# A change to a kernel

A Trainium2 kernel in Tile. Each change is traced through the code before it is run; then its result is given, and at the end why.

## The inputs

From the reference program:

~~~python
D_MODEL = 2048
BATCH = 1
SEQ = 256
DEPTH = 2
N_MIXERS = 3
ROPE_THETA = 500000.0
ROPE_FRACTION = 4
Q_BLOCK = 128
NORM_EPS = 1e-6
ADA_CHUNKS = 6
FFN_HIDDEN = -(-8 * D_MODEL // (3 * 256)) * 256
DA_HEADS = D_MODEL // 128
DA_QK_DIM = 64
DA_V_DIM = 2 * DA_QK_DIM
DA_Q_COLS = DA_HEADS * 2 * DA_QK_DIM
DA_IN = 2 * DA_Q_COLS + DA_HEADS * DA_V_DIM
SSD_INNER = 2 * D_MODEL
SSD_HEAD_DIM = 64
SSD_HEADS = SSD_INNER // SSD_HEAD_DIM
SSD_GROUPS = 8
SSD_HPG = SSD_HEADS // SSD_GROUPS
SSD_STATE = 128
SSD_CONV = 4
SSD_CHUNK = 128
SSD_CONV_DIM = SSD_INNER + 2 * SSD_GROUPS * SSD_STATE
SSD_IN = SSD_INNER + SSD_CONV_DIM + SSD_HEADS
SA_HEADS = D_MODEL // 128
SA_KV_HEADS = 4
SA_HEAD_DIM = 128
SA_REP = SA_HEADS // SA_KV_HEADS
IDX_HEADS = 16
IDX_DIM = 64
TOPK_MAX = 256
SA_IN = SA_HEADS * SA_HEAD_DIM + 2 * SA_KV_HEADS * SA_HEAD_DIM + IDX_HEADS * IDX_DIM + IDX_DIM + IDX_HEADS
kernel_name = 'hybrid_diffattn_ssd_dsa_block'
~~~

The reference program's inputs, by name, type and shape:

~~~text
x: float32 [1, 256, 2048]
c: float32 [1, 2048]
positions: int32 [1, 256]
norm1_g: float32 [2, 2048]
norm2_g: float32 [2, 2048]
ada_w: float32 [2, 2048, 12288]
ada_b: float32 [2, 12288]
ffn_w_gate_up: float32 [2, 2048, 11264]
ffn_w_down: float32 [2, 5632, 2048]
da_w_in: float32 [1, 2048, 6144]
da_w_out: float32 [1, 2048, 2048]
da_q_norm_g: float32 [1, 64]
da_k_norm_g: float32 [1, 64]
da_lambda_q1: float32 [1, 64]
da_lambda_k1: float32 [1, 64]
da_lambda_q2: float32 [1, 64]
da_lambda_k2: float32 [1, 64]
da_subln_g: float32 [1, 128]
ssd_w_in: float32 [1, 2048, 10304]
ssd_conv_w: float32 [1, 4, 6144]
ssd_conv_b: float32 [1, 6144]
ssd_dt_bias: float32 [1, 64]
ssd_a_log: float32 [1, 64]
ssd_d_skip: float32 [1, 64]
ssd_norm_g: float32 [1, 4096]
ssd_w_out: float32 [1, 4096, 2048]
sa_w_in: float32 [0, 2048, 4176]
sa_w_out: float32 [0, 2048, 2048]
sa_q_norm_g: float32 [0, 128]
sa_k_norm_g: float32 [0, 128]
sa_idx_k_norm_g: float32 [0, 64]
~~~

## The kernel

This version passes the check below. Parts that the changes do not touch are left out, as marked.

~~~python
import math
from collections import deque
from contextlib import ExitStack
import concourse.bass as bass
import concourse.tile as tile
from concourse import mybir
from concourse.bass_isa import ReduceOp
from concourse.masks import make_identity
from concourse._compat import with_exitstack
F32 = mybir.dt.float32
F32R = mybir.dt.float32r
BF16 = mybir.dt.bfloat16
# ... lines 13 to 17 left out
PSUM = bass.MemoryType.PSUM
D = 2048
T = 256
F = 5632
EPS = 1e-6
# ... lines 23 to 36 left out
METER = 10000.0
# ... lines 38 to 42 left out
def unit_blocks(w, rows, chunks):
# ... lines 44 to 46 left out
    for col, n in chunks:
        b = w[:, col:col + n].reshape(k // rows, rows // 128, 128, n)
        parts.append(np.ascontiguousarray(b.transpose(0, 2, 1, 3)).reshape(-1))
    return np.concatenate(parts)
class Units:
    def __init__(self, flat, k, rows, chunks, offset=0):
        self.flat, self.k, self.rows = flat, k, rows
        self.at = {}
        for col, n in chunks:
            self.at[col] = (offset, n)
            offset += k * n
        self.end = offset
    def unit(self, row, col, n):
        o, width = self.at[col]
        assert n == width and row % self.rows == 0
        a = self.rows // 128
        return bass.AP(tensor=self.flat.tensor, offset=self.flat.offset + o + row * n,
# ... lines 64 to 73 left out
def block_kernel(ctx: ExitStack, tc: tile.TileContext, x, x_t, columns_in, ssd_columns, da_columns, c, ada_w,
# ... lines 75 to 77 left out
    ada_head = Units(ada_w, D, 512, chunks_of(512, 256))
    ada_first = Units(ada_w, D, 256, [(512 * i, 512) for i in range(1, 8)], ada_head.end)
    ada_rows, o = {}, ada_first.end
    for l in range(2):
        for v in range(2 - 2 * l, 6):
            ada_rows[l, v] = Units(ada_w, D, 128, chunks_of(D, 1024), o)
            o = ada_rows[l, v].end
    ffn_gu = [Units(ffn_gu, D, 256, chunks_of(2 * F), l * 2 * D * F) for l in range(2)]
    ffn_dn = [Units(ffn_dn, F, 256, chunks_of(D), l * D * F) for l in range(2)]
    da_in, da_out = Units(da_in, D, 256, chunks_of(3 * D)), Units(da_out, D, 256, chunks_of(D))
    ssd_in, ssd_out = Units(ssd_in, D, 256, SSD_CHUNKS), Units(ssd_out, 2 * D, 256, chunks_of(D))
    pe, act, dve, pool, sp = nc.tensor, nc.scalar, nc.vector, nc.gpsimd, nc.sync
    load = {"pe": 0.0, "dve": 0.0, "dma": 0.0}
    class Metered:
        def __init__(self, engine, key, cost):
            self.engine, self.key, self.cost = engine, key, cost
        def __getattr__(self, name):
            fn = getattr(self.engine, name)
            def issue(dst, *a, **k):
                load[self.key] += self.cost(dst, a, k)
                return fn(dst, *a, **k)
# ... lines 99 to 106 left out
    const = ctx.enter_context(tc.tile_pool(name="const", bufs=1))
# ... lines 108 to 112 left out
    sm = ctx.enter_context(tc.tile_pool(name="sm", bufs=16))
    psum = ctx.enter_context(tc.tile_pool(name="psum", bufs=4, space=PSUM))
    ctx.enter_context(tc.manual_schedule())
    def bank(tag):
        return psum.tile([128, 512], F32, tag=tag, name=tag, bufs={"mm": 4, "wk": 3, "po": 1}[tag])
    def tmp(name="tmp"):
        return t2.tile([128, 512], F32, tag="t2", name=name)
    def small(n, name="sm"):
        return sm.tile([128, 8], F32, tag="sm", name=name)[:, :n]
    def bcast(ap1, n):
        return bass.AP(tensor=ap1.tensor, offset=ap1.offset, ap=[[0, 128], [1, n]])
    fifo = deque()
    lagging = []
    waiting = {"u": 0, "a": 0}
# ... lines 127 to 129 left out
    ada = {"rate": 0.0, "acc": 0.0}
    free = {"wk": 3, "po": 1, "epi": EPI, "e0": 3, "e1": 1, "on": 1}
# ... lines 132 to 135 left out
    def give(what, n=1):
# ... lines 137 to 142 left out
    def step_all():
# ... lines 144 to 148 left out
        if pending and gap["n"] <= 0 and pending[0][0]():
            _, g, n = pending.popleft()
# ... lines 151 to 153 left out
    def room():
        if not ada.get("metered"):
            return True
        if max(load["dve"] + 1200.0 * len(ripe), load["dma"]) > load["pe"] + ada["metered"]:
            return False
        return True
    def tick():
# ... lines 161 to 164 left out
        ada["acc"] = min(ada["acc"] + ada["rate"], 4.0)
        for k in ("dve", "dma"):
            load[k] = max(load[k], load["pe"] - 4000.0)
        while ada["acc"] >= 1.0 and len(jobs) > ada.get("floor", 0) and room():
            jobs.popleft()()
            ada["acc"] -= 1.0
        if not jobs:
            ada["acc"] = 0.0
# ... lines 173 to 186 left out
    def pop():
        kind, fn = fifo.popleft()
        if kind == "c":
            fn()
            return
        if waiting["u"] <= 1:
            low_parts()
        done = fn()
# ... lines 195 to 197 left out
    def flush():
        low_parts()
        while fifo:
            pop()
    def call(fn):
        fifo.append(("c", fn))
    def split_unit(w, row, col, n, p=wp, at=slice(0, 2)):
        raw = rawp.tile([128, 2, 512], F32, tag="raw", name="raw")
        load["dma"] += 730.0 * (at.stop - at.start)
        sp.dma_start(raw[:, at, :n], w.unit(row, col, n)[:, at, :])
        wh = p.tile([128, 2, 512], F32R, tag="wh", name="wh", bufs=W_BUFS)
        wl = p.tile([128, 2, 512], F32R, tag="wl", name="wl", bufs=W_BUFS)
        act.copy(wh[:, at, :n], raw[:, at, :n])
        low_parts()
        lagging.append(lambda: dve.tensor_tensor(wl[:, at, :n], raw[:, at, :n], wh[:, at, :n].bitcast(F32),
                                                 op=ALU.subtract))
        return wh, wl
    def low_parts():
        while lagging:
            lagging.pop(0)()
    def push_unit(w, row, col, n, mm, at=slice(0, 2)):
        while waiting["u"] >= limit["u"]:
            pop()
        u = split_unit(w, row, col, n, at=at)
        waiting["u"] += 1
        fifo.append(("u", lambda: mm(u)))
    def push_raw(w, row, col, fn, ring, n=512):
        while waiting["a"] >= limit["a"]:
            pop()
        raw = ring.tile([128, 1024 // n, n], F32, tag="araw", name="araw", bufs=A_BUFS)
        load["dma"] += 1460.0
        sp.dma_start(raw, w.unit(row, col, n))
        waiting["a"] += 1
        fifo.append(("a", lambda: fn(raw)))
    def products(ps, hl, half, w, n, first, last, tiles=(0, 1)):
# ... lines 233 to 239 left out
    def feature_products(bk, hl, half, w, n, first, last):
        h, l = hl
        wh, wl = w
        for a in range(2):
            k = 2 * half + a
            for v, m in ((wh, h), (wh, l), (wl, h)):
                for f in range(n // 128):
                    o = (f % 2) * 256
                    pe.matmul(bk()[f // 2][:, o:o + 256], v[:, a, f * 128:(f + 1) * 128],
                              m[:, k, :], start=first and a == 0 and v is wh and m is h and f % 2 == 0,
                              stop=last and a == 1 and v is wl, skip_group_check=True)
    class Banks:
# ... lines 252 to 254 left out
        def __call__(self):
            if self.b is None:
                self.b = [bank(t) for t in self.tags]
# ... lines 258 to 264 left out
    def push_k4(bk, hq, w, row, col, n, first, last, keep=False, between=None):
# ... lines 266 to 277 left out
            push_unit(w, row + half * 256, col, n, lambda u, half=half: run(u, half))
            if between and half == 0:
                between()
        if keep:
            low_parts()
    def act_tiles():
        return (actp.tile([128, 4, 256], F32R, tag="ah", name="ah"),
                actp.tile([128, 4, 256], F32R, tag="al", name="al"))
    def blocks(hl):
        return [tuple(t[:, :, b * 128:(b + 1) * 128] for t in hl) for b in range(2)]
    def split_act(parts):
        h, l = act_tiles()
        for at, src in parts:
            act.copy(at(h), src)
            dve.tensor_tensor(at(l), src, at(h).bitcast(F32), op=ALU.subtract)
        return blocks((h, l))
    def halfwords(src, p):
        h = p.tile([128, 2, 512], U16, tag="halfwords", name="halfwords", bufs=4)
        act.copy(h, src.bitcast(U16).rearrange("p (f e) -> p e f", e=2))
        return h
    def turn(h, p):
        t = p.tile([128, 8, 128], U16, tag="turned", name="turned", bufs=4)
        sp.dma_start_transpose(t, h.rearrange("p e f -> p (e f)"))
        return t
    def words(dst, t):
        act.copy(dst.bitcast(U16).rearrange("p k (t e) -> p k t e", e=2),
                 t.rearrange("p (e k) t -> p k t e", e=2))
# ... lines 305 to 311 stand in the diff
    act.activation(cT, cols[:, 0:16], AF.Silu)
    xt = [const.tile([128, D], F32, name=f"x_{b}") for b in range(2)]
    xq = [[xt[b][:, q * 512:(q + 1) * 512] for q in range(4)] for b in range(2)]
    ones = const.tile([128, 1], F32, name="ones")
    dve.memset(ones, 1.0)
    neghalf = const.tile([128, 16], F32, name="neghalf")
    pool.memset(neghalf, -0.5)
    c32 = const.tile([128, 1], F32, name="c32")
    pool.memset(c32, 1.0 / 32.0)
    n1c = [gcols[:, 0:16], gcols[:, 16:32]]
    n2c = [gcols[:, 32:48], gcols[:, 48:64]]
    b_cols = {(l, v): bias_cols[l][:, 16 * i:16 * i + 16] for l in range(2) for i, v in enumerate((0, 1, 3, 4))}
    subc = const.tile([128, 1], F32, name="subc")
    def rstd_of(ss, n, count, name, v=None):
        v = small(n, name) if v is None else v
        pool.tensor_scalar(v, ss, 1.0 / count, EPS, op0=ALU.mult, op1=ALU.add)
        pool.tensor_tensor(v, v, neghalf[:, :n], op=ALU.pow)
        return v
    ssq = [[const.tile([128, 4], F32, name=f"ssq_{l}_{b}") for b in range(2)] for l in range(2)]
    def square_sum(src, dst):
# ... lines 332 to 347 stand in the diff
        def unit(hf, j, i):
            def run():
                if not (i or j):
                    st[hf] = finish(hf)
                raw = rawp.tile([128, 2, 512], F32, tag="raw", name="raw")
                rv = raw.rearrange("p a n -> p (a n)")
                load["dma"] += 1460.0
                sp.dma_start(rv, ada_rows[layer, vec].unit((8 * hf + j) * 128, i * 1024, 1024)[:, 0, :])
                def use():
                    t, done = st[hf]
                    dst = (part1 if i else t)[:, j:j + 1]
                    dve.scalar_tensor_tensor(rv, rv, 1.0, c_rows[i], op0=ALU.mult, op1=ALU.mult, accum_out=dst)
                    if i and j == 7:
                        dve.tensor_tensor(t, t, part1, op=ALU.add)
                        done()
                ripe.append([RIPE, use])
            return run
        for hf in halves:
            for j in range(8):
                for i in range(2):
                    jobs.append(unit(hf, j, i))
    known = set()
    def fin_column(nm, key, bias, g=None):
        whole = mods[nm, key] = const.tile([128, 16], F32, name=f"{nm}{key}")
        def begin(hf):
            sl = slice(8 * hf, 8 * hf + 8)
            t = whole[:, sl]
            def done():
                dve.tensor_tensor(t, t, bias[:, sl], op=ALU.add)
                if g is not None:
                    dve.scalar_tensor_tensor(t, t, 1.0, g[:, sl], op0=ALU.add, op1=ALU.mult)
                known.add((nm, key, hf))
            return t, done
        return begin
    gate_cols = const.tile([128, 32], F32, name="gate_cols")
    pool.memset(gate_cols, 0.0)
    gate_dram = tc.dram_tile([2, 8, 128], F32, name="gate_row")
    def fin_gate(key):
        n = ("m0", "f0", "m1", "f1").index(key)
        def begin(hf):
            t = gate_cols[:, 8 * hf:8 * hf + 8]
            def steps():
                b = small(8, "gate_bias")
                o = 209 + 16 * n + 8 * hf
                sp.dma_start(b, columns_in[:, o:o + 8])
                yield
                dve.tensor_tensor(t, t, b, op=ALU.add)
                rows = tmp("grows")[:, 0:32]
                dve.transpose(rows, gate_cols)
                yield
                for q in range(4):
                    o = 32 * q + 8 * hf
                    sp.dma_start(gate_dram[hf][:, 32 * q:32 * q + 32], rows[o:o + 8, :])
                for _ in range(3):
                    yield
                if ("G", key) not in mods:
                    mods["G", key] = rowp.tile([128, D], F32, tag="gate", name="gate")
                sp.dma_start(mods["G", key][:, hf * 1024:(hf + 1) * 1024],
                             bcast(gate_dram[hf].rearrange("k p -> (k p)"), 1024))
                known.add(("G", key, hf))
            return t, lambda: start(steps())
        return begin
    def start(gen):
        if next(gen, StopIteration) is not StopIteration:
            active.append(gen)
        return gen
    class Norm:
        def __init__(self, par, S, Tm):
            self.par, self.S, self.Tm = par, S, Tm
            self.ps, self.r = {}, {}
            self.h, self.whole = {}, {}
        def rstd(self, b):
            s = small(1, "ssum")
            dve.tensor_reduce(s, ssq[self.par][b], axis=AX.X, op=ALU.add)
            self.r[b] = rstd_of(s, 1, D, "rstd")
        def scaled(self, b, q, on_dve=False):
            xn = tmp("xn")
            if on_dve:
                dve.tensor_scalar(xn, xq[b][q], self.r[b], None, op0=ALU.mult)
            else:
                act.mul(xn, xq[b][q], self.r[b])
            return xn
        def transposes(self, b, q, xn, tag="wk"):
            ps = bank(tag)
            for i in range(4):
                pe.transpose(ps[:, i * 128:(i + 1) * 128], xn[:, i * 128:(i + 1) * 128], ident)
            self.ps[b, q] = ps
        def finish(self, b, q, on_act=False, later=False):
            ps = self.ps.pop((b, q))
            hm = tmp("hm")
# ... lines 438 to 441 left out
            hm3 = hm.rearrange("p (k t) -> p k t", k=4)
# ... lines 443 to 451 left out
            for a in range(2):
                k2 = slice(2 * a, 2 * a + 2)
                act.copy(h[:, k2, :], hm3[:, k2, :])
# ... lines 455 to 474 left out
    def cross(end, norm, w, col, n, bk, leave):
        resid, xs = end["resid"], end["xs"]
        def first(b, q, halves=(0, 1)):
# ... lines 478 to 507 left out
        norm.transposes(1, 1, xn[1], "po")
# ... lines 509 to 514 left out
        low_parts()
# ... lines 516 to 524 left out
        norm.transposes(1, 3, xn3[1], "po")
        norm.push_q(3, w, col, n, bk)
        norm.finish(0, 3)
        low_parts()
        norm.finish(1, 3, True)
    def cross_half(end, norm, w, col, n, bk, leave, ncol, nbk, collect):
        resid, xs = end["resid"], end["xs"]
        def first(b, q, halves=(0, 1)):
# ... lines 533 to 560 left out
        norm.transposes(1, 1, xn[1], "po")
# ... lines 562 to 565 left out
        low_parts()
# ... lines 567 to 571 left out
        low_parts()
    def late_norm(norm, key):
        while not all((v, key, 1) in known for v in "ST"):
# ... lines 575 to 586 left out
    def residual(ps, b, ch, gate, par, final=False):
        t = tmp("res")
        dve.tensor_tensor(t, ps, gate[:, ch * 512:(ch + 1) * 512], op=ALU.mult)
        dve.tensor_tensor(xq[b][ch], xq[b][ch], t, op=ALU.add)
        if final:
            q = sp if ch == 3 else pool
# ... lines 593 to 595 left out
    def residuals(bk, ch, key, par, final=False, blocks=(0, 1)):
        while ("G", key, ch // 2) not in known:
            step_all()
        for b in blocks:
            residual(bk()[b], b, ch, mods["G", key], par, final)
# ... lines 601 to 604 left out
    first = phs.enter_context(tc.tile_pool(name="first", bufs=1))
    held = {}
    def open_dp():
        phs.close()
        held["dp"] = pha.enter_context(tc.tile_pool(name="dp", bufs=1))
# ... lines 610 to 616 left out
    def small_loads():
        sp.dma_start(da_cols, da_columns[:, 0:36])
        sp.dma_start(lv, da_columns[:, 36:292].rearrange("p (i d) -> p i d", i=4))
    ls = dc.tile([128, 2], F32, name="ls")
    def rotary_tables():
# ... lines 622 to 626 left out
        lm = tmp("lm")[:, :128].rearrange("p (i d) -> p i d", i=2)
# ... lines 628 to 686 left out
    S0 = const.tile([128, 16], F32, name="S0")
    T0 = const.tile([128, 16], F32, name="T0")
    norm_a = Norm(0, S0, T0)
    granules = [(0,), (1,)] + [(2 * g, 2 * g + 1) for g in range(1, 8)]
    last_granule = len(granules) - 1
    def push_mods(g, item):
        st = {}
        nk = len(granules[g])
        sl = slice(granules[g][0], granules[g][0] + nk)
        def products_of(tiles):
            for k, w in tiles:
                t = k % 4
                pe.matmul(st["ps"][32 * t:32 * t + 32, :256 * nk], cT32[:, k, :], w, start=(k < 4), stop=(k >= 12),
                          tile_position=(0, 32 * t), skip_group_check=True)
        def use(raw, u):
            if u == 0:
                st["ps"] = bank(("po", "wk")[g % 2])
            if nk == 1:
                products_of([(4 * u + t, raw[:, t, :]) for t in range(4)])
            elif u % 2 == 0:
                st["raw"] = raw
            else:
                products_of([(2 * u - 2 + t, (st["raw"], raw)[t // 2][:, t % 2, :]) for t in range(4)])
            if u == 4 * nk - 1:
                st["sb"] = tmp("adasb")
                act.copy(st["sb"][:, :256 * nk], st["ps"][:, :256 * nk])
        def finish():
# ... lines 714 to 719 stand in the diff
        for u in range(4 * nk):
            item(u)
            if nk == 1:
                push_raw(ada_head, u * 512, g * 256, lambda raw, u=u: use(raw, u), first, 256)
            else:
                push_raw(ada_first, u * 256, (g - 1) * 512, lambda raw, u=u: use(raw, u), first)
        return finish
    def x_feature(k):
        return xt[k // 8][:, (k % 8) * 256:(k % 8 + 1) * 256]
# ... lines 729 to 752 stand in the diff
        ps = held["rps"] = bank("wk")
        for b in range(2):
            o = slice(b * 128, b * 128 + 128)
            pe.matmul(ps[:, o], held["r"][:, o], ident, start=True, stop=True)
        scale_tiles(0, 1)
    def scale_tiles(k, n):
        v = x_quarter(k // 4)[:, (k % 4) * 256:(k % 4 + n) * 256].rearrange("p (k t) -> p k t", k=n)
        dve.tensor_tensor(v, v, held["rps"][:, None, 0:256].to_broadcast([128, n, 256]), op=ALU.mult)
    def norm_granule(g):
        nk, k0 = len(granules[g]), granules[g][0]
        q, o = k0 // 4, slice(k0 % 4, k0 % 4 + nk)
        if q not in norm_a.whole:
            norm_a.whole[q] = act_tiles()
            norm_a.h[q] = blocks(norm_a.whole[q])
        h, l = norm_a.whole[q]
# ... lines 768 to 774 stand in the diff
    keys = [(0, 0), (0, 1), (0, 2), (1, 0), (1, 1), (1, 2), (2, 0), (2, 1), (2, 2), (3, 0), (3, 1), (3, 2)]
    n_early = N_EARLY
    part = {}
    ready = {}
    def epilogue(nm, dst, n, src):
        A, Bt = tabs[nm]
        yield from take("epi")
        sqs = []
        for b in range(2):
            sq = tmp("sq")
            act.activation(sq, src[b], AF.Square)
            sqs.append(sq)
        yield
        rs = []
        for b in range(2):
            ss = small(8, "qss")
            dve.tensor_reduce(ss, sqs[b].rearrange("p (g d) -> p g d", d=64), axis=AX.X, op=ALU.add)
            if nm == "q":
                rs.append(rstd_of(ss, 8, 64, "rq", dc.tile([128, 8], F32, name=f"rq{n}_{b}")))
            else:
                rs.append(rstd_of(ss, 8, 64, "qr"))
        if nm == "q":
            rq[keys[n][0]] = [r.rearrange("p (h c) -> p c h", c=2) for r in rs]
        yield
        if nm == "k":
            yield
        q3 = [src[b].rearrange("p (g d) -> p g d", d=64) for b in range(2)]
# ... lines 802 to 805 left out
        for b in range(2):
            rt = held["dp"].tile([128, 8, 16], F32, tag="rt", name="rt", bufs=2)
# ... lines 808 to 818 left out
        for b in range(2):
            yield from take("wk")
            ps = bank("wk")
# ... lines 822 to 829 left out
    def complete(n, src, in_psum):
# ... lines 831 to 834 left out
        if in_psum and n in (6, 7):
# ... lines 836 to 838 left out
            for b in range(2):
                act.copy(tiles[b], src[b])
            src = tiles
        elif in_psum:
            while ahead():
                step_all()
            if i < 2:
                tiles = []
                for b in range(2):
                    t = held["dp"].tile([128, 512], F32, tag="qn", name="qn", bufs=2)
                    act.copy(t, src[b])
                    tiles.append(t)
                src = tiles
        def steps(src=src):
            while ahead():
                yield
            if i == 2:
                v = held["dp"].tile([128, 2, 512], F32, tag="v", name="v", bufs=2)
                for b in range(2):
                    act.copy(v[:, b, :], src[b])
                ready[n] = v
            else:
                dst = held["dp"].tile([128, 4, 256], F32, tag=f"{nm}T", name=f"{nm}T", bufs=2)
# ... lines 862 to 868 left out
    def attend(hg, qb, heads):
# ... lines 870 to 873 left out
        sc = [bank("wk"), bank("wk")]
        s3 = [t.rearrange("p (h k) -> p h k", k=nk) for t in sc]
        for cc in range(2):
            pe.matmul(s3[cc][:, :, nk - 128:], identb, negm[:, None, :].to_broadcast([128, nh, 128]), start=True,
                      stop=False, skip_group_check=True)
        for i, h in enumerate(heads):
            for cc in range(2):
                r = slice(64 * cc, 64 * cc + 64)
                pe.matmul(s3[cc][:, i, :], qT[r, h, qb * 128:(qb + 1) * 128], kT[r, h, :nk], start=False,
                          stop=True, skip_group_check=True)
        yield from take("e0")
        yield from take("e1")
        if heads[0] == 0:
            r0s[hg, qb] = small(4, "r0")
        yield
        mx, sums = small(8, "mx"), small(8, "sums")
        e = []
        rqs = rq[hg][qb][:, :, heads[0]:heads[0] + nh]
        for cc in range(2):
            m, n = mx[:, 4 * cc:4 * cc + nh], sums[:, 4 * cc:4 * cc + nh]
            dve.tensor_reduce(m, s3[cc], axis=AX.X, op=ALU.max, negate=True)
            dve.tensor_tensor(m, m, rqs[:, cc, :], op=ALU.mult)
            ex = held["dp"].tile([128, 512], F32, tag=f"e{cc}", name=f"e{cc}", bufs=(3, 1)[cc])
# ... lines 897 to 903 left out
        r0 = r0s[hg, qb]
        rr = r0[:, heads[0]:heads[0] + nh]
        dve.reciprocal(rr, sums[:, 0:nh])
        rc = mx[:, 0:nh]
        dve.reciprocal(rc, sums[:, 4:4 + nh])
        dve.scalar_tensor_tensor(rc, sums[:, 0:nh], nlam, rc, op0=ALU.mult, op1=ALU.mult)
# ... lines 910 to 915 left out
        ps = bank("wk")
# ... lines 917 to 922 left out
        act.copy(a, p3)
# ... lines 924 to 928 left out
        if heads[0] == 0:
            yield from take("po")
            pos[hg, qb] = bank("po")
        while (hg, qb) not in pos:
            yield
        po = pos[hg, qb]
        for i, h in enumerate(heads):
            for kb in range(qb + 1):
                pe.matmul(po[:, h * 128:(h + 1) * 128], a[:, i, kb * 128:(kb + 1) * 128],
# ... lines 938 to 944 left out
        sq = tmp("osq")
        ss = small(4, "oss")
        for h in range(4):
            hs = slice(h * 128, (h + 1) * 128)
            act.activation(sq[:, hs], po[:, hs], AF.Square, accum_out=ss[:, h:h + 1])
        yield
        pool.tensor_tensor(ss, ss, r0, op=ALU.mult)
        pool.tensor_tensor(ss, ss, r0, op=ALU.mult)
        r = rstd_of(ss, 4, 128, "orr")
        pool.tensor_tensor(r, r, r0, op=ALU.mult)
        yield
        yield
        on = held["dp"].tile([128, 512], F32, tag="on", name="on", bufs=1)
        dve.tensor_tensor(on.rearrange("p (h d) -> p h d", d=128), po.rearrange("p (h d) -> p h d", d=128),
                          r[:, :, None].to_broadcast([128, 4, 128]), op=ALU.mult)
        give("po")
        yield
        yield from take("wk")
        ps = bank("wk")
# ... lines 964 to 980 left out
    def push_early(n, g):
# ... lines 982 to 984 left out
        tiles = tuple(k % 2 for k in granules[g])
# ... lines 986 to 993 left out
        push_unit(wi, k0 // 2 * 256, i * D + hg * 512, 512, run, slice(tiles[0], tiles[-1] + 1))
        def collect():
# ... lines 996 to 999 left out
                           .rearrange("p a n -> p (a n)") for b in range(2)]
            for b in range(2):
                if new and (b == 0 or g):
                    act.copy(part[n][b], bk()[b])
                elif new:
                    dve.tensor_copy(part[n][b], bk()[b])
                else:
                    dve.tensor_tensor(part[n][b], part[n][b], bk()[b], op=ALU.add)
            if g == last_granule:
                complete(n, part[n], False)
        if not keep:
            call(collect)
    dot_job(0, 2, fin_gate("m0"))
    fins = [fin_column("T", "f0", b_cols[0, 3]), fin_column("S", "f0", b_cols[0, 4], n2c[0])]
    for hf in range(2):
        for i in range(2):
            dot_job(0, 3 + i, fins[i], halves=(hf,))
    for q in range(4):
        sp.dma_start(x_quarter(q), x_t[q])
    dve.tensor_scalar(subc, gcols[:, 64:65], 1.0 - LAMBDA_INIT, None, op0=ALU.mult)
    token_sums()
    todo = deque()
    span = {"from": 0, "to": 0}
    at = {"p": 0}
    finishes, done = [], []
    def normed(g):
        norm_granule(g)
# ... lines 1027 to 1040 stand in the diff
            dve.tensor_copy(identb, ident)
        elif i == 1 and g > 1:
            call(finishes[g - 1])
        elif i == 2 and g > 1:
            while todo:
                push_early(*todo.popleft())
            for fn in (low_parts, lambda: normed(g - 1)):
                call(fn)
            push_early(orders[g - 1][0], g - 1)
        if g == 1 and i:
            call(lambda: scale_tiles(4 * i, 4))
        if g == 2 and i == 0:
            small_loads()
        if i == first:
            while g - 1 not in done:
                pop()
            todo.extend((n, g - 1) for n in orders[g - 1][1:])
            lead = 2 if g == 1 else 0
            span.update({"from": at["p"] - lead, "to": at["p"] + 8 - lead, "n": len(todo)})
        while todo and len(todo) * (span["to"] - span["from"]) > span["n"] * (span["to"] - at["p"]):
            push_early(*todo.popleft())
    for g in range(last_granule + 1):
# ... lines 1063 to 1069 stand in the diff
        if k == 1:
            for fn in (finishes[last_granule], low_parts, lambda: norm_granule(last_granule)):
                call(fn)
        if todo:
            push_early(*todo.popleft())
    call(open_dp)
    for n in orders[last_granule]:
        push_early(n, last_granule)
    call(lambda: ada.update(rate=DA_RATE, metered=METER))
    def load_x():
        for b in range(2):
            sp.dma_start(xt[b], x[0, b * 128:(b + 1) * 128, :])
    for n in range(n_early, 12):
        if n == n_early + 1:
            call(load_x)
        hg, i = keys[n]
        bk = Banks()
        norm_a.push(wi, i * D + hg * 512, 512, bk)
        call(lambda n=n, bk=bk: complete(n, bk(), True))
    wo = da_out
    call(lambda: hurry.append(1))
    bks = [Banks(t) for t in (("mm", "mm"), ("mm", "mm"), ("wk", "wk"), ("wk", "po"))]
    for ch in (0, 1):
        for g in range(3):
            push_k4(bks[ch], lambda g=g: oT[g], wo, g * 512, ch * 512, 512, g == 0, False)
    call(flush_steps)
    call(lambda: hurry.clear())
# ... lines 1097 to 1100 left out
    call(lambda: ada.update(rate=1.0, metered=0, floor=24))
# ... lines 1102 to 1116 left out
    def dump(end):
# ... lines 1118 to 1123 left out
        for b in range(2):
            sp.dma_start(out[0, b * 128:(b + 1) * 128, :], xt[b])
    end.update(resid=lambda b: residuals(bks[3], 3, "m0", 1, blocks=(b,)), leave=leave_da)
# ... lines 1127 to 1129 left out
    def ffn(layer, end, first_jobs, final):
        key = f"f{layer}"
# ... lines 1132 to 1134 left out
        norm = Norm(1, mods["S", key], mods["T", key])
        def enter():
# ... lines 1137 to 1142 left out
            ada.update(rate=FFN_RATES[layer][0], metered=0, floor=0)
# ... lines 1144 to 1149 left out
        def keep(i, bk):
            part[i] = halves(slot(i, f"part{i}"))
            for b in range(2):
                act.copy(part[i][b], bk()[b])
        def gate_done(bk, sg, i=None):
            for b in range(2):
                t = tmp("sg")
# ... lines 1157 to 1162 left out
        def up_done(j, bk, sg, i=None):
# ... lines 1164 to 1169 left out
            def rest():
# ... lines 1171 to 1175 left out
                for _ in range(LOADS_AHEAD):
# ... lines 1177 to 1181 left out
                for _ in range(2):
# ... lines 1183 to 1194 left out
        late = late_norm(norm, key)
        bks = [Banks() for _ in lead]
# ... lines 1197 to 1208 left out
        def known_all():
            low_parts()
            while jobs and not all((v, key, 1) in known for v in "ST"):
# ... lines 1212 to 1219 left out
        call(lambda bk=bk, sg=sg: gate_done(bk, sg))
        call(lambda: ada.update(rate=FFN_RATES[layer][1]))
# ... lines 1222 to 1229 left out
        call(lambda: ada.update(rate=len(jobs) / 70))
# ... lines 1231 to 1241 left out
        def down():
            flush_jobs()
            dot_job(layer, 5, fin_gate(key))
            ada["rate"] = 34 / 72
# ... lines 1246 to 1252 left out
        bks = [Banks(t) for t in (("mm", "mm"), ("mm", "mm"), ("wk", "wk"), ("wk", "po"))]
        order = [(j, ch) for j in range(9) for ch in range(4)]
        order += [(j, ch) for j in (9, 10) for ch in range(3)] + [(9, 3), (10, 3)]
        for j, ch in order:
# ... lines 1257 to 1265 left out
            if j == 10 and ch < 3:
                if ch == 0:
                    call(flush_jobs)
                call(lambda ch=ch: residuals(bks[ch], ch, key, 0, final))
        nxt["resid"] = lambda b: residuals(bks[3], 3, key, 0, final, blocks=(b,))
# ... lines 1271 to 1283 left out
    def ssd_load():
        for nm, o, n in (("cw0", 0, 96), ("cw1", 96, 96), ("cb", 192, 80)):
            act.dma_start(H[nm], ssd_columns[:, o:o + n])
        for nm, v in (("dsk", d_skip), ("aneg", a_log), ("dtb", dt_bias)):
            act.dma_start(H[nm], bcast(v[0], 64))
# ... lines 1289 to 1304 left out
    ph, phd, phb, phq = [ExitStack() for _ in range(4)]
    S = {}
    norm = Norm(0, mods["S", "m1"], mods["T", "m1"])
    acd = tc.dram_tile([64, 256], F32, name="acd")
    def enter():
        end["leave"]()
        S["y0"] = ph.enter_context(tc.tile_pool(name="y0", bufs=1))
# ... lines 1312 to 1317 left out
        S["gp"] = phd.enter_context(tc.tile_pool(name="gp", bufs=1, side="right"))
        bp = S["bp"] = phb.enter_context(tc.tile_pool(name="bp", bufs=1, side="right"))
# ... lines 1320 to 1327 left out
        ada.update(rate=0.0)
# ... lines 1329 to 1343 left out
    def conv_tokens(banks, n, dst, cts):
        for b in range(2):
            act.copy(dst[:, :, b * 128:(b + 1) * 128], banks[b][:, :n * 128].rearrange("p (k c) -> p k c", k=n))
        yield
        def transposes(p):
            ps = bank("wk")
# ... lines 1350 to 1355 left out
        ps = transposes(0)
# ... lines 1357 to 1367 left out
    def step_sizes(ps):
# ... lines 1369 to 1384 left out
            dve.tensor_tensor(s, s, z2, op=ALU.mult)
            dve.tensor_scalar(s, s, 2.0 / k, None, op0=ALU.add)
            if k % 4 == 3:
                yield
        yield
        dve.tensor_tensor(s, s, z, op=ALU.mult)
        dve.scalar_tensor_tensor(dt, xr, 0.0, s, op0=ALU.max, op1=ALU.add)
        dve.tensor_tensor(z, dt, H["aneg"][:, None, :].to_broadcast([128, 2, 64]), op=ALU.mult)
        yield
        yield from take("wk")
        ps = bank("wk")
        for b in range(2):
            pe.matmul(ps[:, b * 64:(b + 1) * 64], S["tri"], z[:, b, :], start=True, stop=True)
        pe.matmul(ps[:, 128:192], S["all1"], z[:, 0, :], start=True, stop=True)
        yield
        dve.tensor_copy(acum, ps[:, 0:128].rearrange("p (b h) -> p b h", b=2))
        dve.tensor_tensor(S["toend"], ps[:, 128:192], acum[:, 0, :], op=ALU.subtract)
        give("wk")
        yield
        act.activation(S["toend"], S["toend"], AF.Exp)
        act.activation(S["eac1"], acum[:, 1, :], AF.Exp)
        yield from take("wk")
        ps = bank("wk")
        for b in range(2):
            pe.transpose(ps[0:64, b * 128:(b + 1) * 128], acum[:, b, :], ident)
        yield
        at = bp.tile([64, 256], F32, name="at")
        dve.tensor_copy(at, ps[0:64, 0:256])
        give("wk")
        yield
        sp.dma_start(acd, at)
    def state_products():
        bc, cb, tri = S["bc"], S["cb"], S["tri"]
        for g in range(8):
            yield from take("wk")
            ps = bank("wk")
            pe.matmul(ps[:, 0:256], bc[:, g, 0:128], bc[:, 8 + g, :], start=True, stop=True)
            pe.matmul(ps[:, 256:384], bc[:, g, 128:256], bc[:, 8 + g, 128:256], start=True, stop=True)
            if g % 2:
                yield
            dve.tensor_tensor(cb[:, g, 0:128], ps[:, 0:128], tri, op=ALU.mult)
            act.copy(cb[:, g, 128:256], ps[:, 128:256])
            dve.tensor_tensor(cb[:, g, 256:384], ps[:, 256:384], tri, op=ALU.mult)
            give("wk")
        yield
        phb.close()
        S["y1"] = ph.enter_context(tc.tile_pool(name="y1", bufs=1))
        S["gq"] = phq.enter_context(tc.tile_pool(name="gq", bufs=1, side="right"))
        load_decay(0)
        yield
    def hb(ap):
        return ap[:, :, None].to_broadcast([128, 8, 64])
    def h3(ap):
        return ap.rearrange("p (h d) -> p h d", d=64)
    def x_steps(g, banks):
        gp, h0 = S["gp"], 8 * g
        xc = gp.tile([128, 4, 256], F32, tag="xc", name="xc")
        yield from conv_features(banks, 4, xc, 4 * g)
        for b in range(2):
            yield from take("wk")
            ps = bank("wk")
            for i in range(4):
                pe.transpose(ps[:, i * 128:(i + 1) * 128], xc[:, i, b * 128:(b + 1) * 128], ident)
            yield
            if b == 0:
                while g and ("done", g - 1) not in S:
                    yield
                xdt = S["xdt", g] = gp.tile([128, 2, 512], F32, tag="xdt", name="xdt")
                xsd = S["xsd", g] = gp.tile([128, 2, 512], F32, tag="xsd", name="xsd")
            dve.tensor_tensor(h3(xdt[:, b, :]), h3(ps), hb(S["dt"][:, b, h0:h0 + 8]), op=ALU.mult)
            dve.tensor_tensor(h3(xsd[:, b, :]), h3(ps), hb(H["dsk"][:, h0:h0 + 8]), op=ALU.mult)
            give("wk")
    def load_decay(g):
        abc = S["abc", g] = S["gq"].tile([128, 8, 256], F32, tag="abc", name="abc")
        sp.dma_start(abc, bass.AP(tensor=acd.tensor, offset=acd.offset + 8 * g * 256,
                                  ap=[[0, 128], [256, 8], [1, 256]]))
    def y_steps(g, banks):
        h0 = 8 * g
        while ("abc", g) not in S:
            yield
        sz = S["gq"].tile([128, 2, 512], F32, tag="sz", name="sz")
        for b in range(2):
            act.activation(sz[:, b, :], banks[b], AF.Silu)
        yield
        abc, acum, cb = S["abc", g], S["acum"], S["cb"]
        dec = [abc[:, :, b * 128:(b + 1) * 128] for b in range(2)]
        for b in range(2):
            for h in range(8):
                act.activation(dec[b][:, h, :], dec[b][:, h, :], AF.Relu, bias=acum[:, b, h0 + h:h0 + h + 1],
                               scale=-1.0)
                if h % 4 == 3:
                    yield
        def masked(b):
            cbd = cb[:, g, 0:128] if b == 0 else cb[:, g, 256:384]
            dve.tensor_tensor(dec[b], dec[b], cbd[:, None, :].to_broadcast([128, 8, 128]), op=ALU.mult)
        def intra(b):
            py = bank("wk")
            for h in range(8):
                pe.matmul(py[:, h * 64:(h + 1) * 64], dec[b][:, h, :], xdt[:, b, h * 64:(h + 1) * 64],
                          start=True, stop=True)
            return py
        act.activation(dec[0], dec[0], AF.Exp, scale=-1.0)
        yield
        act.activation(dec[1], dec[1], AF.Exp, scale=-1.0)
        masked(0)
# ... lines 1490 to 1497 left out
        xe = tmp("xe")
# ... lines 1499 to 1506 left out
        yield from take("po")
        pi = bank("po")
# ... lines 1509 to 1513 left out
        ss = [small(1, "yss") for _ in range(2)]
        square_sum(y[0], ss[0])
        yi = tmp("yi")
        dve.tensor_tensor(h3(yi), h3(pi), hb(S["eac1"][:, h0:h0 + 8]), op=ALU.mult)
        dve.tensor_tensor(y[1], y[1], yi, op=ALU.add)
        give("po")
        yield
        if g < 7:
            load_decay(g + 1)
        r = [rstd_of(ss[0], 1, 512, "yr")]
        dve.tensor_tensor(y[1], y[1], sz[:, 1, :], op=ALU.mult)
        yield
        square_sum(y[1], ss[1])
        dve.tensor_scalar(y[0], y[0], r[0], None, op0=ALU.mult)
        yield
        r.append(rstd_of(ss[1], 1, 512, "yr"))
        spare = y_turned(g + 1) if g < 7 else sz
        hs = []
        for b in range(2):
            h = spare[:, b].rearrange("p a t -> p (a t)") if g < 7 else spare[:, b]
            h = h.bitcast(U16)
            act.copy(h.rearrange("p (e f) -> p e f", e=2), y[b].bitcast(U16).rearrange("p (f e) -> p e f", e=2))
            hs.append(h)
            if b:
                S["done", g] = True
            yield
            if b == 0:
                dve.tensor_scalar(y[1], y[1], r[1], None, op0=ALU.mult)
                yield
        yT = y_turned(g)
        for b in range(2):
            sp.dma_start_transpose(half_tiles(yT[:, b]), hs[b])
            yield
    def y_turned(g):
        if ("yT", g) not in S:
            S["yT", g] = S["y0" if g < 4 else "y1"].tile([128, 2, 4, 128], F32, name=f"yT{g}")
        return S["yT", g]
    def half_tiles(t):
        return t.rearrange("p k t -> p (k t)").bitcast(U16).rearrange("p (j t) -> p j t", t=128)
    def y_words(g):
        for b in range(2):
            w = tmp("yw").rearrange("p (k t) -> p k t", k=4)
            yT = S["yT", g][:, b]
            words(w, half_tiles(yT))
            dve.tensor_tensor(yT, w, H["cb"][:, 48 + 4 * g:52 + 4 * g, None].to_broadcast([128, 4, 128]), op=ALU.mult)
    xg, yg = {}, {}
    wi = ssd_in
    for col, n in ((9856, 448), (8192, 512), (8704, 384), (9088, 384), (9472, 384)):
        bk = Banks()
        if n == 448:
            cross(end, norm, wi, col, n, bk, enter)
        else:
            norm.push(wi, col, n, bk, True)
        def take_bc(bk=bk, n=n, col=col):
            nt = 3 if n == 448 else n // 128
            t0 = (col - 8192) // 128
            gens = [(conv_tokens if n == 448 else conv_features)(bk(), nt, S["bc"][:, t0:t0 + nt, :], 32 + t0)]
            if n == 448:
                gens.append(step_sizes(bk()))
            if col == 9472:
                last = gens[0]
                def then():
# ... lines 1576 to 1582 left out
    def split(cp, g):
# ... lines 1584 to 1587 left out
        hl[cp, g] = split_act([(lambda t, b=b: t[:, :, b * 128:(b + 1) * 128], S["yT", g][:, b]) for b in range(2)])
    call(lambda: ada.update(rate=len(jobs) / ADA_UNITS))
# ... lines 1590 to 1612 left out
    bks = [Banks(t) for t in (("mm", "mm"), ("mm", "mm"), ("wk", "wk"), ("wk", "po"))]
# ... lines 1614 to 1643 left out
def kernel(**inputs):
# ... lines 1645 to 1649 left out
    laid = {
        "ada_w": lambda w: [unit_blocks(_np.concatenate([w[0][:, o + 128 * g:o + 128 * g + 128]
                                                         for g in range(2) for o in (0, D)], axis=1),
                                        512, chunks_of(512, 256)),
                            unit_blocks(_np.concatenate([w[0][:, o + 256 * g:o + 256 * g + 256]
                                                         for g in range(1, 8) for o in (0, D)], axis=1),
                                        256, chunks_of(14 * 256)),
                            ] + [unit_blocks(w[l][:, v * D:(v + 1) * D].T, 128, chunks_of(D, 1024))
                                 for l in range(2) for v in range(2 - 2 * l, 6)],
        "ffn_w_gate_up": lambda w: [unit_blocks(w[l], 256, chunks_of(2 * F)) for l in range(2)],
        "ffn_w_down": lambda w: [unit_blocks(w[l], 256, chunks_of(D)) for l in range(2)],
        "da_w_in": lambda w: [unit_blocks(w[0], 256, chunks_of(3 * D))],
        "da_w_out": lambda w: [unit_blocks(w[0], 256, chunks_of(D))],
        "ssd_w_in": lambda w: [unit_blocks(w[0], 256, SSD_CHUNKS)],
        "ssd_w_out": lambda w: [unit_blocks(w[0], 256, chunks_of(D))],
# ... lines 1665 to 1669 left out
    bias = _np.asarray(inputs["ada_b"]).reshape(2, 6, D)
# ... lines 1671 to 1687 left out
    o = nc.dram_tensor("out_0", (1, T, D), F32, kind="ExternalOutput").ap()
# ... lines 1689 to 1692 left out
~~~

## The check

Each version is built for the chip and then run in the instruction-level simulator with its race detector on. The run must end, and the outputs must be finite and agree with the reference within bounds. A version can fail by a data race, a semaphore race, a deadlock, NaN or inf, wrong values, a read of memory that it has not written, or a refusal by the build. The simulator fills memory that was never written with NaN and refuses most reads of bytes that still belong to an earlier tile. Tile gives a tile its slot at its first write; tiles of one tag take their slots in the order in which the code first writes them, while other ready work may be reordered; a deadlock over slots is found when the kernel is built.

## Change 1, to the kernel above

~~~diff
--- before.py
+++ after.py
@@ -305,7 +305,7 @@
     ident = const.tile([128, 128], F32, name="ident")
     make_identity(nc, ident)
     cols = const.tile([128, 209], F32, name="cols")
-    sp.dma_start(cols, columns_in[:, 0:209])
+    act.dma_start(cols, columns_in[:, 0:209])
     gcols = cols[:, 16:81]
     bias_cols = [cols[:, 81:145], cols[:, 145:209]]
     cT = const.tile([128, 16], F32, name="cT")
@@ -332,16 +332,23 @@
         j = tmp("junk")
         act.activation(j, src, AF.Square, accum_out=dst)
     mods = {}
+    busy = tmp("busy")[:, 0:128]
+    pool.memset(busy, 1.0)
+    idle = bank("po")
+    def keep_warm(n):
+        for _ in range(n):
+            pe.matmul(idle[:, 0:128], busy, busy, start=True, stop=True)
     c_rows = [rowp.tile([128, 1024], F32, tag=f"crow{i}", name=f"crow{i}") for i in range(2)]
     for i in range(4):
         ps = bank("mm")
         for k in range(4):
             pe.transpose(ps[:, k * 128:(k + 1) * 128], cT[:, 4 * i + k:4 * i + k + 1].to_broadcast([128, 128]), ident)
         dst = c_rows[i // 2][:, (i % 2) * 512:(i % 2 + 1) * 512]
-        if i % 2:
+        if i == 0:
             act.copy(dst, ps)
         else:
             dve.tensor_copy(dst, ps)
+    keep_warm(8)
     part1 = const.tile([128, 8], F32, name="part1")
     def dot_job(layer, vec, finish, halves=(0, 1)):
         st = {}
@@ -714,6 +721,8 @@
             ps2 = bank("wk")
             for i in range(2 * nk):
                 pe.matmul(ps2[:, i:i + 1], st["sb"][:, i * 128:(i + 1) * 128], c32, start=True, stop=True)
+            if g == 0:
+                keep_warm(5)
             dve.tensor_tensor(T0[:, sl], ps2[:, 0:nk], b_cols[0, 0][:, sl], op=ALU.add)
             dve.tensor_tensor(S0[:, sl], ps2[:, nk:2 * nk], b_cols[0, 1][:, sl], op=ALU.add)
             dve.scalar_tensor_tensor(S0[:, sl], S0[:, sl], 1.0, n1c[0][:, sl], op0=ALU.add, op1=ALU.mult)
@@ -729,24 +738,24 @@
     def x_quarter(q):
         return xt[q // 2][:, (q % 2) * 1024:(q % 2 + 1) * 1024]
     def token_sums():
-        acc = held["sums"] = tmp("xsum")
+        ps = held["sums"] = bank("wk")
         for q in range(4):
             sq = rawp.tile([128, 2, 512], F32, tag="raw", name="xsq").rearrange("p a n -> p (a n)")
             act.activation(sq, x_quarter(q), AF.Square)
-            if q == 0:
-                dve.tensor_tensor(acc, sq[:, :512], sq[:, 512:], op=ALU.add)
-            else:
-                for a in range(2):
-                    dve.tensor_tensor(acc, acc, sq[:, a * 512:(a + 1) * 512], op=ALU.add)
+            dve.tensor_tensor(sq[:, :512], sq[:, :512], sq[:, 512:], op=ALU.add)
+            for a in range(2):
+                for b in range(2):
+                    o = a * 256 + b * 128
+                    pe.matmul(ps[:, b:b + 1], sq[:, o:o + 128], ones, start=not (q or a or b), stop=q == 3 and a == 1,
+                              skip_group_check=True)
+            if q < 3:
+                keep_warm(4)
     def token_rstd():
-        ps = bank("wk")
-        for b in range(2):
-            for a in range(2):
-                o = a * 256 + b * 128
-                pe.matmul(ps[:, b:b + 1], held["sums"][:, o:o + 128], ones, start=a == 0, stop=a == 1)
+        ps = held["sums"]
         ss = small(2, "ss0")
-        dve.tensor_copy(ss, ps[:, 0:2])
-        r = rstd_of(ss, 2, D, "r0")
+        dve.tensor_scalar(ss, ps[:, 0:2], 1.0 / D, EPS, op0=ALU.mult, op1=ALU.add)
+        r = small(2, "r0")
+        pool.tensor_tensor(r, ss, neghalf[:, :2], op=ALU.pow)
         held["r"] = tmp("rbc")[:, :256]
         dve.tensor_copy(held["r"].rearrange("p (b m) -> p b m", b=2), r[:, :, None].to_broadcast([128, 2, 128]))
     def scale_tokens():
@@ -768,7 +777,10 @@
         hm = tmp("hm")[:, :256 * nk].rearrange("p (k t) -> p k t", k=nk)
         for i, k in enumerate(granules[g]):
             act.activation(hm[:, i, :], x_feature(k), AF.Identity, bias=T0[:, k:k + 1], scale=S0[:, k:k + 1])
-        act.copy(h[:, o, :], hm)
+        if g == 0:
+            dve.tensor_scalar(h[:, 0, :], x_feature(0), S0[:, 0:1], T0[:, 0:1], op0=ALU.mult, op1=ALU.add)
+        else:
+            act.copy(h[:, o, :], hm)
         dve.tensor_tensor(l[:, o, :], hm, h[:, o, :].bitcast(F32), op=ALU.subtract)
     oT = [[] for _ in range(4)]
     wi = da_in
@@ -1027,14 +1039,16 @@
         done.append(g)
     def item(i, g):
         if g == 0:
-            if i == 2:
+            if i == 1:
                 call(token_rstd)
+            if i == 3:
+                call(scale_tokens)
             return
         at["p"] += 1
         first = 0 if g == 1 else 3
         if g == 1 and i == 0:
             flush()
-            for fn in (scale_tokens, finishes[0], low_parts, lambda: normed(0)):
+            for fn in (finishes[0], low_parts, lambda: normed(0)):
                 call(fn)
             push_early(orders[0][0], 0)
             call(lambda: scale_tiles(1, 3))
@@ -1063,7 +1077,7 @@
         if g == 3:
             call(lambda: active.append(rotary_tables()))
         if g == 5:
-            call(lambda: ada.update(rate=1.5, metered=METER))
+            call(lambda: ada.update(rate=0.35, metered=METER))
         finishes.append(push_mods(g, lambda i, g=g: item(i, g)))
     call(lambda: ada.update(rate=0.0, acc=0.0))
     for k in range(max(2, len(todo))):
~~~

### Trace

1. Hunks, in order.
- `cols` load moves from the `sp` queue to the `act` queue.
- New `busy` (tag `t2`, 128 columns, memset by `pool`), `idle = bank("po")`, and `keep_warm(n)`. It issues n fp32 matmuls into `idle[:, 0:128]`. `c_rows` copies: i = 0 on ACT, the rest on DVE. Then `keep_warm(8)`.
- `finish` of `push_mods`: `keep_warm(5)` for g = 0.
- `token_sums`: the sums now accumulate in a `wk` bank. `keep_warm(4)` follows q = 0, 1, 2.
- `token_rstd`: reads that bank. DVE does the scale and epsilon, `pool` does the power.
- `norm_granule`: for g = 0, `h` is written by DVE.
- `item`: `token_rstd` at i = 1, `scale_tokens` at i = 3, and the latter leaves the g = 1 list.
- `ada` rate becomes 0.35 at g = 5.

2. The `cols` load. Is the read by `act.activation(cT, cols[:, 0:16], AF.Silu)` still ordered? Both are tile accesses that Tile tracks, and a DMA from ACT is a legal hardware-queue DMA with no cast. The consumer waits for the full completion count. Closed.

3. `c_rows`. i = 0 and 1 write halves of `c_rows[0]`, i = 2 and 3 halves of `c_rows[1]`. Each `mm` bank is [128, 512] fp32, 2 KiB, with four slots for four tiles. Moving i = 1, 3 from ACT to DVE and i = 2 on DVE as before leaves every half written once.

4. Operands of `keep_warm`. `busy` is [128, 128] fp32 in SBUF, filled with 1.0 before its first read. Output is 128 partitions by 128 fp32, 512 bytes in one bank. Each matmul has start and stop, and nothing reads `idle`. GpSimd touches only SBUF for the memset. Legal. `busy` stays live until the last `keep_warm`, one `t2` slot; the former `xsum` slot is gone. The depth of `t2` is in a line left out.

5. `token_sums` values. The square tile is 1024 wide: four features-tiles by 256 tokens. The in-place add over identical ranges folds it to 512, two tiles of 256.
- q = 0, a = 0, b = 0: o = 0, start true, clears the bank's bits over all four quadrants and writes column 0.
- q = 0, a = 0, b = 1: o = 128, start false, column 1 has a clear bit, so it overwrites.
- q = 0, a = 1: o = 256 and 384, both columns accumulate.
- q = 1 and 2: all four matmuls accumulate; q = 3, a = 1 carries stop.
The Trainium skill's PSUM page states that a matmul without `first_mm` overwrites where the bit is clear and adds where it is set, which is exactly this idiom. `keep_warm(4)` between the groups has start true, but `idle` is in another bank, and the clear covers only its own 2 KiB bank. No partial sum is lost.

6. `token_rstd`. `ss = ps * (1/D) + EPS` reads one PSUM input on DVE. `r` is a new `small(2)` written by `pool.tensor_tensor(r, ss, neghalf[:, :2], op=ALU.pow)`, all in SBUF. The same formula as `rstd_of`. `r[:, :, None]` has shape [128, 2, 1], broadcast to [128, 2, 128]. The values agree.

7. Moved calls. For g = 0, `item(u)` runs before `push_raw` of u. `token_rstd` enters the fifo ahead of raw unit 1, `scale_tokens` ahead of unit 3. `held["sums"]` was set by `token_sums` before any of these, and `held["r"]` precedes `held["rps"]`. At g = 1, i = 0, `flush()` empties the fifo, then `finishes[0]` and `normed(0)` run, so `scale_tiles(0, 1)` has preceded the reads of `x_feature(0)`.
`wk` live banks: the sums end at `token_rstd`, then `rps`, `ps2` of g = 0 and the `wk` bank of g = 1 come, at most three of three. This fits.

8. `norm_granule(0)`. Granule 0 is `(0,)`, so o = slice(0, 1), and `h[:, 0, :]` is the same [128, 256] region. DVE computes x * S0 + T0 into an F32R tile, as DVE already writes F32R tiles elsewhere. `l` is `hm - h`, so any rounding difference from ACT's fused form falls into `l`. Correct.

9. The `po` tag. `bank` gives `po` one buffer: `bufs={"mm": 4, "wk": 3, "po": 1}`. Who holds it, and until when?
- `keep_warm(8)` makes the first write of `idle`, which takes the only `po` slot.
- `token_sums` writes `idle` again, 3 times 4 matmuls.
- g = 0, u = 0: `use` runs `st["ps"] = bank(("po", "wk")[g % 2])`, that is `bank("po")`, a second `po` tile. Its first write is a matmul of `products_of`, with nk = 1 over tiles 0 to 3.
- g = 0, u = 3: `act.copy(st["sb"]..., st["ps"]...)` ends the second tile's life.
- g = 1, i = 0: `call(finishes[0])`. There `ps2` is made from `st["sb"]`, then `if g == 0: keep_warm(5)` writes `idle` again.
The release of `idle` depends on every accessor, so on these last five matmuls as well.

10. Does something free the slot earlier? `idle` is one tile made once, outside `keep_warm`; no new `bank("po")` is taken per call. The first matmul into `st["ps"]` needs the slot of `idle`. That slot comes free only after `keep_warm(5)`. On PE, `keep_warm(5)` is written after the `ps2` matmuls, which read `st["sb"]`, which ACT copies from `st["ps"]`. In written order the cycle is: `st["ps"]` waits for the release of `idle`, the release waits for `keep_warm(5)`, and that stands behind matmuls fed by `st["ps"]`.

11. Could the five matmuls be moved ahead? Their data needs are only `busy` and `idle`, so they are not tied to `st["sb"]` by data, and a scheduler that hoists ready work could run them first and break the cycle. The kernel enters `tc.manual_schedule()`, and its `take`/`give` counters for `wk` and `po` ensure that a bank's last use is written before the next taker. That design fits instruction order kept as written, under which no hoist occurs. This is the one uncertain point. The `free` counter for `po` does not know of `idle` either, but its users come later.

12. Remaining place: the rate 0.35 only slows the `jobs` queue; the wait loops `while ("G", key, ch // 2) not in known: step_all()` and the `flush_jobs` calls remain. The bodies are partly left out, and the printed lines show no missing value.

13. Weighing. Arithmetic, operands and the shared accumulation bank hold. The fault found is in the single `po` slot: a tile alive from before g = 0 until `finishes[0]` surrounds another tile of the same one-slot tag. With the written order kept, this cannot be scheduled and is met at build, before any value is computed. The forecast is a deadlock over the `po` slot; the remaining chance of passing rests on ready matmuls being hoisted.

Verdict before the run: it deadlocks (chance of passing: 27 in 100).

### Result

The version deadlocked.

~~~text
DeadlockException: Deadlock detected!
Tile po_225 (needed by I-226, InstMatmult from kernel.py::98) is waiting for a slot of tag 'po' (without tag= or offset=, a tile's tag is its name) of pool 'psum' (bufs=1); all of that tag's slots are held by po_105.
Tile araw_366 (needed by I-367, InstDMACopy from kernel.py::229) is waiting for a slot of tag 'araw' (without tag= or offset=, a tile's tag is its name) of pool 'first' (bufs=9); all of that tag's slots are held by araw_217, araw_219, araw_221, araw_223, araw_289, araw_291, araw_299, araw_315, araw_353.
If the tiles on a line above must be live at the same time, raise bufs= for their tag or give some of them another tag.
  line 1703, in kernel: with tile.TileContext(nc) as tc:
~~~

## Trying a fix

Steps 9 and 10 found it: po_105 is `idle`, po_225 is `st["ps"]` of granule 0, and araw_366 likely queues behind that stall. The repair must end `idle` with each call; the 4 + 3 + 1 banks leave no PSUM for another tag.

~~~diff
--- before.py
+++ after.py
@@ -335,6 +335,6 @@
     busy = tmp("busy")[:, 0:128]
     pool.memset(busy, 1.0)
-    idle = bank("po")
     def keep_warm(n):
+        idle = bank("po")
         for _ in range(n):
             pe.matmul(idle[:, 0:128], busy, busy, start=True, stop=True)
~~~

Each call now owns a `po` tile that ends with its own matmuls. The tiles follow one another: eight, three times four, `st["ps"]` of granule 0, five, then `st["ps"]` of granule 2; no lifetime surrounds another. The `act.copy` of `st["ps"]` is written before `finishes[0]`. The remaining risk is `busy`, which keeps a `t2` slot until `finishes[0]` in a pool whose depth is left out, and a fault hidden behind the deadlock. Chance of passing: 86 in 100.

The patched version passed the check.

The run confirms that a tile per call ends the deadlock, and the `araw` line went with it; the patched version was not run on a chip. The patch cures the fault for the check and gives up no part of the change: all warm-up matmuls stay. Giving only `keep_warm(5)` a tile of its own would also end the overlap, so ending `idle` with each call is not the only repair, as the try had it; that form was not run. The other hunks passed together; none was tested alone.

## Why change 1 failed

The deciding rule is that a slot is freed only after every access to its tile, so in a tag with one buffer the last access of one tile must not stand behind work that needs the next. It comes from the build's release rule and the `bufs` of `bank`. Before the change, the `po` tiles of the even granules each ended with the `act.copy` into `st["sb"]`, ahead of the next taker, and no tile was held across them.

On a chip. The build stops while the instructions are being ordered, so no program exists and nothing reaches a chip.

The trace in hindsight. The forecast was right, and by the real cause. Steps 9 and 10 decided it, and step 9's counts hold on recount: 3 times 4 matmuls in `token_sums`, the copy at u = 3, five more in `finish`.

Step 11 left open, as a guess about `manual_schedule()`, whether ready matmuls might be hoisted out of the cycle; the message settles that they did not rescue this build. The trace did not foresee the knock-on line about the held `araw` slots. Step 4 on the depth of `t2` and step 12 on `flush_jobs` rested on lines left out. The shared accumulation bank of step 5 remains in the patched version, which passed with `busy` still live until the last `keep_warm`.

To carry over. When a change adds a long-lived tile to a tag, list every other tile of that tag first written between its first write and its last access, whether a read or a write. With one buffer, check whether that last access stands behind work needing the other tile; with more buffers, check whether such tiles can hold all the slots at once.
